# A change to a kernel

A Trainium2 kernel in Tile. Each change is traced through the code before it is run; then its result is given, and at the end why.

## The inputs

From the reference program:

~~~python
D_MODEL = 2048
BATCH = 1
SEQ = 256
DEPTH = 2
MIX_WIDTH = D_MODEL
DN_HEADS = 8
DN_HEAD_DIM = (MIX_WIDTH // 2) // DN_HEADS
DN_WIDTH = DN_HEADS * DN_HEAD_DIM
CONV_K = 4
CHUNK = 64
AT_HEAD_DIM = 64
AT_Q_HEADS = (MIX_WIDTH - DN_WIDTH) // AT_HEAD_DIM
AT_KV_HEADS = 2
AT_WIDTH = AT_Q_HEADS * AT_HEAD_DIM
AT_KV_WIDTH = AT_KV_HEADS * AT_HEAD_DIM
WINDOW = 128
ROPE_THETA = 10000.0
COL_SIZES = (3 * DN_WIDTH, DN_WIDTH, DN_HEADS, DN_HEADS, AT_WIDTH, AT_KV_WIDTH, AT_KV_WIDTH)
IN_COLS = 3 * DN_WIDTH + DN_WIDTH + 2 * DN_HEADS + AT_WIDTH + 2 * AT_KV_WIDTH
FFN_DIM = ((8 * D_MODEL + 3 * 256 - 1) // (3 * 256)) * 256
N_MOD = 6
EPS = 1e-6
kernel_name = "hybrid_deltanet_swa_sink_adaln_block"
_drawn_inputs = setup_inputs
def setup_inputs(seed: int = 0) -> dict:
    key = jax.random.key(seed)
    ks = jax.random.split(key, 20)
    f32 = jnp.float32
    nrm = lambda k, shp, s: jax.random.normal(k, shp, f32) * s
    return {
        "x": nrm(ks[0], (BATCH, SEQ, D_MODEL), 1.0),
        "c": nrm(ks[1], (BATCH, D_MODEL), 1.0),
        "ln_mix": 1.0 + nrm(ks[2], (DEPTH, D_MODEL), 0.02),
        "ln_ffn": 1.0 + nrm(ks[3], (DEPTH, D_MODEL), 0.02),
        "w_ada": nrm(ks[4], (DEPTH, D_MODEL, N_MOD * D_MODEL), D_MODEL ** -0.5),
        "b_ada": nrm(ks[5], (DEPTH, N_MOD * D_MODEL), 0.02),
        "w_in": nrm(ks[6], (DEPTH, D_MODEL, IN_COLS), D_MODEL ** -0.5),
        "dn_conv_w": nrm(ks[7], (DEPTH, CONV_K, 3 * DN_WIDTH), CONV_K ** -0.5),
        "dn_a_log": jnp.log(jax.random.uniform(ks[8], (DEPTH, DN_HEADS), f32, 1.0, 16.0)),
        "dn_dt_bias": jnp.log(jnp.expm1(jax.random.uniform(ks[9], (DEPTH, DN_HEADS), f32, 0.001, 0.1))),
        "dn_norm_w": 1.0 + nrm(ks[10], (DEPTH, DN_HEAD_DIM), 0.02),
        "attn_sinks": nrm(ks[11], (DEPTH, AT_Q_HEADS), 0.5),
        "w_out": nrm(ks[12], (DEPTH, MIX_WIDTH, D_MODEL), MIX_WIDTH ** -0.5),
        "w_gate_up": nrm(ks[13], (DEPTH, D_MODEL, 2 * FFN_DIM), D_MODEL ** -0.5),
        "w_down": nrm(ks[14], (DEPTH, FFN_DIM, D_MODEL), FFN_DIM ** -0.5),
        "ln_final": 1.0 + nrm(ks[15], (D_MODEL,), 0.02),
    }
def setup_inputs(seed=0):
    import zlib
    import numpy as np
    out = dict(_drawn_inputs(seed))
    spreads = {}
    factors = {'ln_mix': 3.748,
     'ln_ffn': 3.098,
     'dn_norm_w': 6.136,
     'attn_sinks': 42.515,
     'ln_final': 7.824}
    for name, (base, spread) in spreads.items():
        noise = np.random.default_rng([zlib.crc32(name.encode()), seed]).standard_normal(out[name].shape)
        drawn = base * np.exp(spread * noise) if base else spread * noise
        out[name] = __import__('jax').numpy.asarray(drawn.astype(out[name].dtype))
    for name, factor in factors.items():
        out[name] = (out[name] * factor).astype(out[name].dtype)
    return out
~~~

## The kernel

This version passes the check below. Parts that the changes do not touch are left out, as marked.

~~~python
import numpy as np
import concourse.bass as bass
import concourse.tile as tile
from concourse import mybir
F32 = mybir.dt.float32
F32R = mybir.dt.float32r
AF = mybir.ActivationFunctionType
ALU = mybir.AluOpType
PSUM = bass.MemoryType.PSUM
D, T, L, H, NH, FT = 2048, 256, 2, 8, 16, 44
KT = D // 128
NF, NB = 11, 4
EPS = 1e-6
LEVELS = (1, 2, 4, 8, 16, 32, 64)
NEG = -1e30
class Cols:
    def __init__(self):
        self.n, self.at = 0, {}
    def add(self, name, n):
        self.at[name] = (self.n, n)
        self.n += n
# ... lines 22 to 31 left out
def constants():
# ... lines 33 to 45 left out
    return np.concatenate([np.asarray(out[k], np.float32) for k in CONST.at], 1)
class Build:
    def __init__(self, tc, sb, ps):
        self.tc, self.nc, self.sb, self.ps = tc, tc.nc, sb, ps
        self.k = 0
    def t(self, tag, shape, dt=F32, bufs=None):
        self.k += 1
        return self.sb.tile(shape, dt, tag=tag, name=f"{tag}_{self.k}", bufs=bufs)
    def big(self):
        self.k += 1
        return self.ps.tile([128, 512], F32, tag="pm", name=f"pm_{self.k}", bufs=3)
# ... lines 57 to 62 stand in the diff
        self.b, self.units, self.got = b, [], {}
        self.loaded = self.used = 0
    def add(self, src, n):
        self.units.append((src, n))
    def load(self, upto):
        b = self.b
        while self.loaded < min(upto, len(self.units)):
            src, n = self.units[self.loaded]
            w = b.t("w", [128, 1024], bufs=4)
            b.nc.sync.dma_start(out=w[:, : n * 128], in_=src)
            self.got[self.loaded] = [w, []]
            self.loaded += 1
    def split(self, u, part):
        if u >= len(self.units):
            return
        self.load(u + 1)
        b, n = self.b, self.units[u][1]
        w, parts = self.got[u]
        if len(parts) > part:
            return
        lo, hi = 4 * part, min(n, 4 * part + 4)
        if hi <= lo:
            return
        wh = b.t("wh", [128, 4, 128], F32R, bufs=8)
        wl = b.t("wl", [128, 4, 128], F32R, bufs=8)
        wv = w[:, lo * 128 : hi * 128].rearrange("p (k c) -> p k c", c=128)
        b.nc.scalar.copy(out=wh[:, : hi - lo, :], in_=wv)
        b.nc.vector.tensor_tensor(
            out=wl[:, : hi - lo, :], in0=wv, in1=wh[:, : hi - lo, :].bitcast(F32), op=ALU.subtract
        )
        parts.append((wh, wl))
    def pair(self, u, k):
        wh, wl = self.got[u][1][k // 4]
        return wh[:, k % 4, :], wl[:, k % 4, :]
def trunk(tc, xT, bada, crow, par, con, w_in, w_ba, w_ada, w_out, w_gu, w_dn, out):
    nc = tc.nc
    with (
        tc.tile_pool(name="sb", bufs=1) as sb,
        tc.tile_pool(name="ps", bufs=1, space=PSUM) as ps,
# ... lines 102 to 112 stand in the diff
        nc.sync.dma_start(out=cn, in_=con)
        def P(name, lo=0, hi=None):
            a, n = PAR.at[name]
            return pr[:, a + lo : a + (n if hi is None else hi)]
        def C(name):
            a, n = CONST.at[name]
            return cn[:, a : a + n]
# ... lines 120 to 127 stand in the diff
        W = Weights(b)
        for l in range(L):
            for i in range(42):
                for u in range(2):
                    W.add(w_in[l, i][:, u * 1024 : u * 1024 + 1024], 8)
            for half in range(2):
                for c in range(KT):
                    W.add(w_out[l, half, c // 2][:, (c % 2) * 1024 : (c % 2) * 1024 + 1024], 8)
            for nb in range(NB):
                for f in range(NF):
                    for g in range(2):
                        for u in range(2):
                            W.add(w_gu[l, nb * NF + f, g][:, u * 1024 : u * 1024 + 1024], 8)
                for k in range(KT):
                    W.add(w_dn[l, nb, k][:, 0:768], 6)
                    W.add(w_dn[l, nb, k][:, 768:1408], 5)
        per_layer = len(W.units) // L
        for i in range(4):
            cv = cs[:, i * 512 : i * 512 + 512]
            th = b.t("kq", [128, 512], bufs=2)
            nc.scalar.activation(out=th, in_=cv, func=AF.Tanh, scale=0.5)
            nc.vector.tensor_scalar(out=th, in0=th, scalar1=0.5, scalar2=0.5, op0=ALU.mult, op1=ALU.add)
            nc.vector.tensor_tensor(out=cv, in0=th, in1=cv, op=ALU.mult)
        class Ada:
            def __init__(self):
                self.todo = [
                    (l, m, k, i) for l in range(L) for m in (1, 0, 2, 4, 3, 5) for k in range(KT) for i in range(2)
                ]
                self.pos = {it: n for n, it in enumerate(self.todo)}
# ... lines 157 to 164 stand in the diff
                    if u < uu:
                        return lo_n + int((n - lo_n) * (u - lo_u) / (uu - lo_u) + 0.999)
                    lo_n, lo_u = n, uu
                return lo_n
            def load(self, tag="wada", unit=0):
                l, m, k, i = self.todo[self.nload]
                w = b.t(tag, [128, 1024], bufs=4 if tag == "w" else 3)
                nc.sync.dma_start(out=w, in_=w_ada[l, m, k][:, i * 1024 : i * 1024 + 1024])
                self.tiles[self.nload] = (w, unit)
                self.nload += 1
            def compute(self, eng):
                l, m, k, i = self.todo[self.ndone]
# ... lines 177 to 228 stand in the diff
            wh, wl = wp
            nc.tensor.matmul(q, wh, a[:, 0, :], start=first, stop=False)
            nc.tensor.matmul(q, wh, a[:, 1, :], start=False, stop=False)
            nc.tensor.matmul(q, wl, a[:, 0, :], start=False, stop=last)
        def gemm(acts):
            q = b.big()[:, 0:T]
            n, done = len(acts), 0
            while done < n:
                u = W.used
# ... lines 238 to 262 stand in the diff
                    W.split(u + 4 + k // 8, k // 4 % 2)
                    W.load(u + 4 + k // 4)
            for v in range(4):
                W.got.pop(u + v)
            W.used += 4
            W.load(W.used + W.AHEAD)
# ... lines 269 to 285 stand in the diff
            else:
                nc.vector.tensor_tensor(out=sums[key], in0=sums[key], in1=sq, op=ALU.add)
        def rms(key):
            s = sums[key]
# ... lines 290 to 296 stand in the diff
            dg = b.t("do", [128, 2, 128], bufs=2)
            for tb in range(2):
                nc.vector.tensor_scalar(out=dg[:, tb, :], in0=ident, scalar1=r[:, tb : tb + 1], scalar2=None, op0=ALU.mult)
            q2 = b.small()
            nc.tensor.matmul(q2[:, 0:T], ones, dg.rearrange("p a c -> p (a c)"), start=True, stop=True)
            rb = b.t("ry", [128, T], bufs=2)
# ... lines 303 to 308 stand in the diff
            for v in range(4):
                for part in range(2):
                    W.split(W.used + v, part)
            hs = []
            def make():
                for k in range(KT):
                    y = b.t("th", [128, T], bufs=2)
                    nc.vector.scalar_tensor_tensor(
                        out=y, in0=x[:, k, :], scalar=g[:, k : k + 1], in1=rb, op0=ALU.mult, op1=ALU.mult
                    )
                    a = act_tile()
                    s1 = M(l, sh, k, k + 1)
                    nc.scalar.activation(out=a[:, 0, :], in_=y, func=AF.Identity, bias=s1)
                    nc.vector.scalar_tensor_tensor(
                        out=a[:, 1, :], in0=y, scalar=s1, in1=a[:, 0, :].bitcast(F32), op0=ALU.add, op1=ALU.subtract
                    )
# ... lines 325 to 345 stand in the diff
                    nc.tensor.matmul(
# ... lines 347 to 368 stand in the diff
            nc.vector.tensor_tensor(out=s2, in0=s, in1=s, op=ALU.mult)
            nc.vector.tensor_scalar(out=y, in0=s2, scalar1=2.0 / 15, scalar2=2.0 / 13, op0=ALU.mult, op1=ALU.add)
# ... lines 371 to 411 stand in the diff
            ss, sms = [b.small() for _ in range(2)], []
            for lo, hi, k0, k1 in ((0, 128, 0, 128), (128, 384, 0, 256)):
                for hh in range(2):
                    at = slice(hh * 64, hh * 64 + 64)
# ... lines 416 to 421 stand in the diff
                for tb, lo, hi in SPANS:
                    ma = C("amask")[:, 128:256] if tb == 0 else C("amask")
                    nc.vector.tensor_tensor_reduce(
                        out=sm[:, lo:hi], in0=s[:, lo:hi], in1=ma, scale=1.0, scalar=-3e38,
                        op0=ALU.add, op1=ALU.max, accum_out=mx[:, tb : tb + 1],
                    )
                nm = b.t("anm", [128, 2], bufs=2)
# ... lines 429 to 434 stand in the diff
                    nc.scalar.activation(
                        out=sm[:, lo:hi], in_=sm[:, lo:hi], func=AF.Exp, bias=nm[:, tb : tb + 1], scale=0.125,
# ... lines 437 to 456 stand in the diff
                o0, o1 = (pv[:, tb * 128 + hh * 64 : tb * 128 + hh * 64 + 64] for tb in range(2))
# ... lines 458 to 487 stand in the diff
        for s in LEVELS:
# ... lines 489 to 516 stand in the diff
                nc.vector.tensor_tensor_reduce(
                    out=junk, in0=src, in1=ident, scale=1.0, scalar=4 * EPS, op0=ALU.mult, op1=ALU.add,
                    accum_out=sk[:, tb : tb + 1],
                )
            sc = b.t("sc", [128, 2], bufs=2)
            nc.vector.reciprocal(out=sc, in_=sk)
# ... lines 523 to 533 stand in the diff
            )
            MT = B[:, 0, :]
# ... lines 536 to 548 stand in the diff
                    src = ident if s == 1 else Wi[:, blk * 128 : blk * 128 + 128]
# ... lines 550 to 555 stand in the diff
                )
# ... lines 557 to 575 stand in the diff
                        )
                for blk in range(2):
                    bs = slice(blk * 128, blk * 128 + 128)
# ... lines 579 to 584 stand in the diff
                        out=we, in0=we, in1=qu[:, 128:256].rearrange("p (m b) -> p m b", b=s), op=ALU.add
# ... lines 586 to 661 stand in the diff
            nc.vector.tensor_scalar(out=t_, in0=P(f"norm_w{l}"), scalar1=0.5, scalar2=None, op0=ALU.mult)
            nw.append(t_)
# ... lines 664 to 731 stand in the diff
            nc.vector.scalar_tensor_tensor(
                out=y, in0=x[:, k, :], scalar=P("ln_final", k, k + 1), in1=rb, op0=ALU.mult, op1=ALU.mult
            )
            nc.sync.dma_start(out=out[k], in_=y)
def kernel(**inputs):
    import concourse.bacc as bacc
    from concourse.bass_utils import run_bass_kernel_spmd
    a = {k: np.asarray(v) for k, v in inputs.items()}
    cc = np.ascontiguousarray
    def col(v):
        return v.reshape(-1, 128).T
# ... lines 743 to 745 left out
    for l in range(L):
# ... lines 747 to 775 left out
    args = [nc.dram_tensor(n, v.shape, mybir.dt.from_np(v.dtype), kind="ExternalInput").ap() for n, v in ins.items()]
    args.append(nc.dram_tensor("out", (KT, 128, T), F32, kind="ExternalOutput").ap())
# ... lines 778 to 782 left out
~~~

## The check

Each version is built for the chip and then run in the instruction-level simulator with its race detector on. The run must end, and the outputs must be finite and agree with the reference within bounds. A version can fail by a data race, a semaphore race, a deadlock, NaN or inf, wrong values, a read of memory that it has not written, or a refusal by the build. The simulator fills memory that was never written with NaN and refuses most reads of bytes that still belong to an earlier tile. Tile gives a tile its slot at its first write; tiles of one tag take their slots in the order in which the code first writes them, while other ready work may be reordered; a deadlock over slots is found when the kernel is built.

## Change 1, to the kernel above

~~~diff
--- before.py
+++ after.py
@@ -57,6 +57,35 @@
     def small(self):
         self.k += 1
         return self.ps.tile([128, 512], F32, tag="psm", name=f"psm_{self.k}", bufs=5)
+P_, V_ = "P", "V"
+class Steps:
+    def __init__(self):
+        self.live = []
+    def add(self, gen, phase=V_, wait=1):
+        item = [gen, phase, wait]
+        self.live.append(item)
+        return item
+    def run(self, phase):
+        for item in list(self.live):
+            if item[1] != phase:
+                continue
+            if item[2] > 0:
+                item[2] -= 1
+                continue
+            try:
+                r = next(item[0])
+            except StopIteration:
+                self.live.remove(item)
+                continue
+            item[1], item[2] = r if isinstance(r, tuple) else (r, 0)
+    def tick(self, between=None):
+        self.run(P_)
+        if between:
+            between()
+        self.run(V_)
+    def drain(self):
+        while self.live:
+            self.tick()
 class Weights:
     AHEAD, SPLIT = 6, 2
     def __init__(self, b):
@@ -102,11 +131,14 @@
         tc.manual_schedule(),
     ):
         b = Build(tc, sb, ps)
+        S = Steps()
         pr = b.t("par", [128, PAR.n])
         cn = b.t("con", [128, CONST.n])
         x = b.t("x", [128, KT, T])
         cs = b.t("cs", [128, D])
+        mod = b.t("mod", [128, L, 96])
         nc.sync.dma_start(out=cs, in_=crow)
+        nc.sync.dma_start(out=mod, in_=bada)
         nc.sync.dma_start(out=pr, in_=par)
         nc.sync.dma_start(out=x[:, 0:8, :], in_=xT[:, 0:8, :])
         nc.sync.dma_start(out=x[:, 8:16, :], in_=xT[:, 8:16, :])
@@ -120,8 +152,6 @@
         ident, triX, ls = C("ident"), C("triX"), C("ls")
         tri, ones = triX[:, 0:128], triX[:, 128:256]
         one = ones[:, 0:1]
-        mod = b.t("mod", [128, L, 96])
-        nc.sync.dma_start(out=mod, in_=bada)
         half_c = b.t("halfc", [128, 2, 2])
         nc.vector.memset(half_c[:, 0, :], 0.5)
         nc.vector.memset(half_c[:, 1, :], -0.5)
@@ -157,8 +187,7 @@
                 self.nload = self.ndone = 0
                 self.tiles = {}
                 e = lambda l, u: l * per_layer + u - 8
-                self.due = [(64, 0), (96, e(0, 84)), (160, e(0, 116)), (192, e(0, 160)), (256, e(1, 0)),
-                            (288, e(1, 84)), (352, e(1, 116)), (384, e(1, 160))]
+                self.due = [(64, 0), (160, e(0, 116)), (192, e(0, 160)), (288, e(1, 0)), (352, e(1, 116)), (384, e(1, 160))]
             def want(self, u):
                 lo_n, lo_u = self.due[0]
                 for n, uu in self.due[1:]:
@@ -177,52 +206,40 @@
                 w, _ = self.tiles.pop(self.ndone)
                 self.ndone += 1
                 if i == 0:
-                    self.part = b.t("n2", [128, 2], bufs=3)
-                ci, pi = cs[:, i * 1024 : i * 1024 + 1024], self.part[:, i : i + 1]
+                    self.part = b.t("n2", [128, 2], bufs=4)
+                part = self.part
+                ci, pi = cs[:, i * 1024 : i * 1024 + 1024], part[:, i : i + 1]
                 if eng == "dve":
                     nc.vector.tensor_tensor_reduce(
                         out=w, in0=w, in1=ci, scale=1.0, scalar=0.0, op0=ALU.mult, op1=ALU.add, accum_out=pi
                     )
                 else:
                     nc.gpsimd.tensor_tensor(out=w, in0=w, in1=ci, op=ALU.mult)
-                    yield
+                    yield V_, 3
                     nc.scalar.activation(out=w, in_=w, func=AF.Copy, accum_out=pi)
+                    yield V_, 1
                 if i == 1:
-                    at, part = m * 16 + k, self.part
+                    at = m * 16 + k
                     nc.vector.scalar_tensor_tensor(
                         out=mod[:, l, at : at + 1], in0=part[:, 0:1], scalar=part[:, 1:2],
                         in1=mod[:, l, at : at + 1], op0=ALU.add, op1=ALU.add,
                     )
-            def run(self, gen):
-                for _ in gen:
-                    pass
             def through(self, l, m):
                 last = self.pos[l, m, KT - 1, 1]
                 while self.ndone <= last:
                     if self.nload == self.ndone:
                         self.load()
-                    self.run(self.compute("dve"))
-            def unit(self, u, tick):
-                if tick == 0:
+                    for _ in self.compute("dve"):
+                        pass
+            def unit(self, u, t, ffn):
+                if t == 0:
                     n = min(self.want(u + 3), len(self.todo))
                     while self.nload < n and self.nload - self.ndone < 3:
                         self.load(unit=u)
-                elif self.nload > self.ndone and self.tiles[self.ndone][1] <= u - 2:
-                    eng = "dve" if (self.ndone // 2) % 3 == 2 else "pool"
-                    gen = self.compute(eng)
-                    if next(gen, 0) is None:
-                        bg.insert(0, gen)
+                elif t == 2 and self.nload > self.ndone and self.tiles[self.ndone][1] <= u - 2:
+                    S.add(self.compute("dve" if ffn and (self.ndone // 2) % 2 else "pool"), wait=0)
         ada = Ada()
-        bg = []
-        def tick(width=2):
-            for gen in list(bg[:width]):
-                try:
-                    next(gen)
-                except StopIteration:
-                    bg.remove(gen)
-        def drain(until=None):
-            while bg and (until is None or until in bg):
-                tick()
+        phase = {"ffn": False}
         def M(l, m, lo=0, hi=16):
             return mod[:, l, m * 16 + lo : m * 16 + hi]
         def mm3(q, wp, a, first, last):
@@ -238,25 +255,23 @@
                 m = W.units[u][1]
                 W.split(u, 0)
                 W.split(u, 1)
-                for part in range(2):
-                    W.split(u + W.SPLIT, part)
-                    if part:
+                for t in range((m + 1) // 2):
+                    ada.unit(u, t, phase["ffn"])
+                    if t == 2:
                         W.load(u + W.AHEAD + 1)
-                    ada.unit(u, part)
-                    for k in range(4 * part, min(m, 4 * part + 4)):
+                    S.tick((lambda: W.split(u + W.SPLIT, t // 2)) if t in (0, 2) else None)
+                    for k in range(2 * t, min(m, 2 * t + 2)):
+                        while acts[done + k] is None:
+                            S.tick()
                         mm3(q, W.pair(u, k), acts[done + k], done + k == 0, done + k == n - 1)
-                    tick()
                 W.got.pop(u)
                 W.used += 1
                 done += m
             return q
-        def gemm_pair(acts):
+        def gemm_pair(make):
             qs = [b.big()[:, 0:T] for _ in range(2)]
             u = W.used
-            for v in range(4):
-                for part in range(2):
-                    W.split(u + v, part)
-            for k, a in enumerate(acts()):
+            for k, a in enumerate(make()):
                 for i in range(2):
                     mm3(qs[i], W.pair(u + 2 * i + k // 8, k % 8), a, k == 0, k == KT - 1)
                 if k % 4 == 3:
@@ -269,17 +284,19 @@
             return qs
         def act_tile():
             return b.t("act", [128, 2, T], F32R, bufs=31)
-        def split_act(src):
+        def split_act(src, outs, at):
             a = act_tile()
             nc.scalar.copy(out=a[:, 0, :], in_=src)
+            yield V_
             nc.vector.tensor_tensor(out=a[:, 1, :], in0=src, in1=a[:, 0, :].bitcast(F32), op=ALU.subtract)
-            return a
+            outs[at] = a
         def power(out, in_, which):
             nc.gpsimd.tensor_tensor(out=out, in0=in_, in1=half_c[:, which, :], op=ALU.pow)
         sums = {}
         def square_in(key, k):
             sq = b.t("th", [128, T], bufs=2)
             nc.scalar.activation(out=sq, in_=x[:, k, :], func=AF.Square)
+            yield V_
             if k == 0:
                 sums[key] = b.t("sacc", [128, T], bufs=1)
                 nc.vector.tensor_copy(out=sums[key], in_=sq)
@@ -290,7 +307,7 @@
             q = b.small()
             for tb in range(2):
                 nc.tensor.matmul(q[:, tb : tb + 1], s[:, tb * 128 : (tb + 1) * 128], one, start=True, stop=True)
-            m = b.t("n2", [128, 2], bufs=3)
+            m = b.t("n2", [128, 2], bufs=4)
             nc.vector.tensor_scalar(out=m, in0=q[:, 0:2], scalar1=1.0 / D, scalar2=EPS, op0=ALU.mult, op1=ALU.add)
             r = b.t("n2r", [128, 2], bufs=2)
             power(r, m, 1)
@@ -303,6 +320,7 @@
             nc.scalar.copy(out=rb, in_=q2[:, 0:T])
             return rb
         def normed(key, ln, l, sh, sc):
+            S.drain()
             g = b.t("gain", [128, 16], bufs=2)
             nc.vector.scalar_tensor_tensor(out=g, in0=M(l, sc), scalar=1.0, in1=ln, op0=ALU.add, op1=ALU.mult)
             rb = rms(key)
@@ -325,21 +343,24 @@
                     hs.append(a)
                     yield a
             return hs, make
-        def add_x(q, gt, k):
+        def add_x(q, gt, k, key=None):
             nc.vector.scalar_tensor_tensor(
                 out=x[:, k, :], in0=q, scalar=gt[:, k : k + 1], in1=x[:, k, :], op0=ALU.mult, op1=ALU.add
             )
+            if key:
+                yield V_
+                yield from square_in(key, k)
         def betas(l, hs, got):
             w = b.t("cv", [128, 16, 16], bufs=4)
             nc.sync.dma_start(out=w, in_=w_ba[l])
-            yield
-            yield
+            yield V_, 5
             ws = b.t("kq", [128, 16, 2, 16], F32R, bufs=2)
             nc.scalar.copy(out=ws[:, :, 0, :], in_=w)
+            yield V_
             nc.vector.tensor_tensor(out=ws[:, :, 1, :], in0=w, in1=ws[:, :, 0, :].bitcast(F32), op=ALU.subtract)
-            yield
             ba = b.t("ba", [128, 2, 16], bufs=1)
             for tb in range(2):
+                yield P_
                 q = b.small()
                 for k in range(KT):
                     at = slice(tb * 128, (tb + 1) * 128)
@@ -347,22 +368,25 @@
                         q[:, 0:32], hs[k][:, 0, at], ws[:, k, :, :].rearrange("p a c -> p (a c)"), start=k == 0, stop=False
                     )
                     nc.tensor.matmul(q[:, 0:16], hs[k][:, 1, at], ws[:, k, 0, :], start=False, stop=k == KT - 1)
+                yield V_
                 lo = b.t("balo", [128, 16], bufs=1)
                 nc.scalar.copy(out=lo, in_=q[:, 16:32])
+                yield V_
                 nc.vector.tensor_tensor(out=ba[:, tb, :], in0=q[:, 0:16], in1=lo, op=ALU.add)
-                yield
+            yield V_
             beta = b.t("beta", [128, 2, 8], bufs=2)
             nc.scalar.activation(out=beta, in_=ba[:, :, 0:8], func=AF.Tanh, scale=0.5)
-            nc.vector.tensor_scalar(out=beta, in0=beta, scalar1=0.5, scalar2=0.5, op0=ALU.mult, op1=ALU.add)
             na = b.t("nega", [128, 8], bufs=1)
             nc.scalar.activation(out=na, in_=P(f"a_log{l}"), func=AF.Exp)
-            nc.vector.tensor_scalar(out=na, in0=na, scalar1=-1.0, scalar2=None, op0=ALU.mult)
             v, u, s, s2, y = (b.t(n, [128, 2, 8], bufs=1) for n in ("sp_v", "sp_u", "sp_s", "sp_s2", "sp_y"))
             for tb in range(2):
                 nc.vector.tensor_tensor(out=v[:, tb, :], in0=ba[:, tb, 8:16], in1=P(f"dt{l}"), op=ALU.add)
             nc.vector.scalar_tensor_tensor(out=u, in0=v, scalar=-1.0, in1=v, op0=ALU.mult, op1=ALU.max)
+            yield V_
             nc.scalar.activation(out=u, in_=u, func=AF.Exp, scale=-1.0)
-            yield
+            nc.vector.tensor_scalar(out=beta, in0=beta, scalar1=0.5, scalar2=0.5, op0=ALU.mult, op1=ALU.add)
+            nc.vector.tensor_scalar(out=na, in0=na, scalar1=-1.0, scalar2=None, op0=ALU.mult)
+            yield V_
             nc.vector.tensor_scalar(out=s, in0=u, scalar1=2.0, scalar2=None, op0=ALU.add)
             nc.vector.reciprocal(out=s, in_=s)
             nc.vector.tensor_tensor(out=s, in0=s, in1=u, op=ALU.mult)
@@ -371,41 +395,57 @@
             for n in (11, 9, 7, 5, 3, 1):
                 nc.vector.tensor_tensor(out=y, in0=y, in1=s2, op=ALU.mult)
                 nc.vector.tensor_scalar(out=y, in0=y, scalar1=2.0 / n, scalar2=None, op0=ALU.add)
+                if n in (9, 5):
+                    yield V_
             nc.vector.tensor_tensor(out=y, in0=y, in1=s, op=ALU.mult)
             g = b.t("g", [128, 2, 8], bufs=2)
             nc.vector.scalar_tensor_tensor(out=g, in0=v, scalar=0.0, in1=y, op0=ALU.max, op1=ALU.add)
             for tb in range(2):
                 nc.vector.tensor_tensor(out=g[:, tb, :], in0=g[:, tb, :], in1=na, op=ALU.mult)
             got += [beta, g]
-        def rope(q):
+        def rope(q, res):
             xs = b.t("cv", [128, T], bufs=4)
+            y = b.t("ry", [128, T], bufs=2)
+            nc.vector.tensor_tensor(out=y, in0=q, in1=C("cos"), op=ALU.mult)
             for i in range(4):
                 nc.scalar.copy(out=xs[i * 32 : i * 32 + 32, :], in_=q[(i ^ 1) * 32 : (i ^ 1) * 32 + 32, :])
-            y = b.t("ry", [128, T], bufs=2)
-            nc.vector.tensor_tensor(out=y, in0=q, in1=C("cos"), op=ALU.mult)
+                if i == 1:
+                    yield V_
+            yield V_
             nc.gpsimd.tensor_tensor(out=xs, in0=xs, in1=C("sin"), op=ALU.mult)
+            yield V_, 1
             nc.vector.tensor_tensor(out=y, in0=y, in1=xs, op=ALU.add)
-            return y
+            res.append(y)
         def kv_heads(l, qk, qv, got):
             vT = b.t("cv", [128, T], bufs=4)
             nc.scalar.copy(out=vT, in_=qv)
-            k = rope(qk)
+            res = []
+            yield from rope(qk, res)
+            k = res[0]
+            yield P_
+            v = b.t("av", [128, 2, 128], bufs=1)
+            q = b.small()
+            for tb in range(2):
+                nc.tensor.transpose(q[:, tb * 128 : tb * 128 + 128], vT[:, tb * 128 : tb * 128 + 128], ident)
+            yield V_
+            kks = []
             for n in range(2):
                 kk = b.t("ak", [128, T], bufs=2)
                 for hh in range(2):
                     nc.scalar.copy(out=kk[hh * 64 : hh * 64 + 64, :], in_=k[n * 64 : n * 64 + 64, :])
-                got.append(kk)
-            yield
-            v = b.t("av", [128, 2, 128], bufs=1)
-            q = b.small()
-            for tb in range(2):
-                nc.tensor.transpose(q[:, tb * 128 : tb * 128 + 128], vT[:, tb * 128 : tb * 128 + 128], ident)
-            nc.scalar.copy(out=v.rearrange("p a c -> p (a c)"), in_=q[:, 0:256])
+                kks.append(kk)
+            nc.vector.tensor_copy(out=v.rearrange("p a c -> p (a c)"), in_=q[:, 0:256])
             ns = b.t("nsink", [128, 16], bufs=2)
             nc.vector.tensor_scalar(out=ns, in0=P(f"sink{l}"), scalar1=-1.0, scalar2=None, op0=ALU.mult)
-            got += [v, ns]
+            got += kks + [v, ns]
         SPANS = ((0, 0, 128), (1, 128, 384))
         def attention(l, j, q, kv, outs):
+            res = []
+            yield from rope(q, res)
+            while len(kv) < 4 or (j and outs[j - 1] is None):
+                yield P_
+            yield P_
+            q = res[0]
             kk, v, ns = kv[j // 4], kv[2], kv[3]
             vh = v[:, :, (j // 4) * 64 : (j // 4) * 64 + 64]
             rd = b.t("ard", [128, 2, 2], bufs=2)
@@ -416,6 +456,7 @@
                     c0 = min(lo, 128)
                     nc.tensor.matmul(ss[hh][:, lo:hi], q[at, c0 : c0 + 128], kk[at, k0:k1], start=True, stop=True)
             for hh in range(2):
+                yield V_
                 h, s = 2 * j + hh, ss[hh]
                 sm = b.t("w3", [128, 384], bufs=5)
                 mx = b.t("amx", [128, 2], bufs=2)
@@ -429,6 +470,11 @@
                 nc.vector.tensor_scalar(
                     out=nm, in0=mx, scalar1=-0.125, scalar2=ns[:, h : h + 1], op0=ALU.mult, op1=ALU.min
                 )
+                sms.append((sm, nm))
+            for hh in range(2):
+                yield V_
+                sm, nm = sms[hh]
+                h = 2 * j + hh
                 den = b.t("aden", [128, 2], bufs=2)
                 es = b.t("aes", [128, 2], bufs=2)
                 for tb, lo, hi in SPANS:
@@ -437,20 +483,21 @@
                         accum_out=den[:, tb : tb + 1],
                     )
                 nc.scalar.activation(out=es, in_=nm, func=AF.Exp, bias=P(f"sink{l}", h, h + 1))
-                sms.append((sm, den, es))
-            yield
+                sms[hh] = (sm, den, es)
             pts = []
             for hh in range(2):
+                yield P_
                 sm, den, es = sms[hh]
-                nc.vector.tensor_tensor(out=den, in0=den, in1=es, op=ALU.add)
-                nc.vector.reciprocal(out=rd[:, :, hh], in_=den)
                 qt = b.small()
                 for i in range(3):
                     nc.tensor.transpose(qt[:, i * 128 : i * 128 + 128], sm[:, i * 128 : i * 128 + 128], ident)
+                yield V_
+                nc.vector.tensor_tensor(out=den, in0=den, in1=es, op=ALU.add)
+                nc.vector.reciprocal(out=rd[:, :, hh], in_=den)
                 pt = b.t("w3", [128, 384], bufs=5)
                 nc.scalar.copy(out=pt, in_=qt[:, 0:384])
                 pts.append(pt)
-            yield
+            yield P_
             pv = b.small()
             for hh in range(2):
                 pt = pts[hh]
@@ -458,30 +505,44 @@
                 nc.tensor.matmul(o0, pt[:, 0:128], vh[:, 0, :], start=True, stop=True)
                 nc.tensor.matmul(o1, pt[:, 128:256], vh[:, 0, :], start=True, stop=False)
                 nc.tensor.matmul(o1, pt[:, 256:384], vh[:, 1, :], start=False, stop=True)
+            yield V_
             o = b.t("do", [128, 4, 64], bufs=2)
             nc.vector.tensor_tensor(
                 out=o, in0=pv[:, 0:256].rearrange("p (a c) -> p a c", c=64),
                 in1=rd.rearrange("p a c -> p (a c)").unsqueeze(2).to_broadcast([128, 4, 64]), op=ALU.mult,
             )
-            yield
+            yield P_
             of = o.rearrange("p a c -> p (a c)")
             qo = b.small()
             for tb in range(2):
                 nc.tensor.transpose(qo[:, tb * 128 : tb * 128 + 128], of[:, tb * 128 : tb * 128 + 128], ident)
-            outs[j] = split_act(qo[:, 0:T])
+            yield V_
+            got = [None]
+            yield from split_act(qo[:, 0:T], got, 0)
+            outs[j] = got[0]
         def twice_silu(out, y):
             th = b.t("th", [128, T], bufs=2)
             nc.scalar.activation(out=th, in_=y, func=AF.Tanh, scale=0.5)
+            yield V_
             nc.vector.scalar_tensor_tensor(out=out, in0=th, scalar=1.0, in1=y, op0=ALU.add, op1=ALU.mult)
-        def conv_silu(l, out, q, ct):
+        def conv_silu(l, out, q, ct, st, name):
             cw = P(f"conv{l}", ct * 4, ct * 4 + 4)
             y = b.t("cv", [128, T], bufs=4)
             nc.scalar.activation(out=y, in_=q, func=AF.Copy, scale=cw[:, 3:4])
+            yield V_
             for d in (1, 2, 3):
                 nc.vector.scalar_tensor_tensor(
                     out=y[:, d:], in0=q[:, : T - d], scalar=cw[:, 3 - d : 4 - d], in1=y[:, d:], op0=ALU.mult, op1=ALU.add
                 )
-            twice_silu(out, y)
+                if d == 2:
+                    yield V_
+            yield V_
+            yield from twice_silu(out, y)
+            st[name] = out
+        def gate(q, st):
+            z = b.t("z", [128, T], bufs=2)
+            yield from twice_silu(z, q)
+            st["z"] = z
         def pairs(ap, s):
             return ap.rearrange("p (m two b) -> p m two b", two=2, b=s)
         ytl = {}
@@ -489,28 +550,36 @@
             ytl[s] = b.t(f"Y{s}", [128, 256])
             nc.gpsimd.memset(ytl[s], 0.0)
         def delta(l, h, st, outs):
+            while len(st["bg"]) < 2:
+                yield V_
             beta, g = st["bg"]
             gt = b.t("w3", [128, 384], bufs=5)
             nc.gpsimd.tensor_scalar(out=gt[:, 0:256], in0=triX, scalar1=g[:, 0, h : h + 1], scalar2=None, op0=ALU.mult)
             nc.gpsimd.tensor_scalar(out=gt[:, 256:384], in0=tri, scalar1=g[:, 1, h : h + 1], scalar2=None, op0=ALU.mult)
-            yield
+            yield P_, 3
             qe = b.small()
             nc.tensor.matmul(qe[:, 0:256], ls, gt[:, 0:256], start=True, stop=False)
             nc.tensor.matmul(qe[:, 128:256], ones, gt[:, 256:384], start=False, stop=True)
             nc.tensor.matmul(qe[:, 256:384], ls, gt[:, 256:384], start=True, stop=True)
+            yield V_
             E = b.t("w3", [128, 384], bufs=5)
             nc.scalar.activation(out=E, in_=qe[:, 0:384], func=AF.Exp)
+            yield V_
             ed = E.rearrange("p (a c) -> p a c", c=128)
             for i in (0, 2):
-                nc.gpsimd.tensor_tensor(out=ed[:, i, :], in0=ed[:, i, :], in1=tri, op=ALU.mult)
-            yield
-            while "q" not in st:
-                yield
+                nc.gpsimd.affine_select(
+                    out=ed[:, i, :], in_=ed[:, i, :], pattern=[[1, 128]], compare_op=ALU.is_ge, fill=0.0,
+                    base=0, channel_multiplier=-1,
+                )
+            while "q" not in st or "k" not in st or (h > 1 and outs[h - 2] is None):
+                yield P_
+            yield P_
             kq = st["kq"]
             g1, g2 = b.small(), b.small()
             kqf = kq.rearrange("p a c -> p (a c)")
             nc.tensor.matmul(g1, kq[:, 0, 0:128], kqf, start=True, stop=True)
             nc.tensor.matmul(g2[:, 0:256], kq[:, 0, 128:256], kq[:, :, 128:256], start=True, stop=True)
+            yield V_
             sk = b.t("sk", [128, 2], bufs=2)
             junk = b.t("junk", [128, 128], bufs=2)
             for tb, src in ((0, g1[:, 0:128]), (1, g2[:, 0:128])):
@@ -523,11 +592,13 @@
             nc.vector.tensor_tensor(out=sc, in0=sc, in1=beta[:, :, h], op=ALU.mult)
             rk = b.t("rk", [128, 2], bufs=2)
             power(rk, sk, 0)
+            yield V_
             B = b.t("B", [128, 2, 384], bufs=2)
             nc.vector.scalar_tensor_tensor(
                 out=B[:, :, 0:256], in0=g1.rearrange("p (a c) -> p a c", a=2), scalar=sc[:, 0:1],
                 in1=E[:, 0:256].unsqueeze(1).to_broadcast([128, 2, 256]), op0=ALU.mult, op1=ALU.mult,
             )
+            yield V_
             nc.vector.scalar_tensor_tensor(
                 out=B[:, :, 256:384], in0=g2[:, 0:256].rearrange("p (a c) -> p a c", a=2), scalar=sc[:, 1:2],
                 in1=E[:, 256:384].unsqueeze(1).to_broadcast([128, 2, 128]), op0=ALU.mult, op1=ALU.mult,
@@ -536,13 +607,10 @@
             U = b.t("U", [128, 256], bufs=2)
             Wi = b.t("W", [128, 256], bufs=2)
             U3, MT3 = U.rearrange("p (a c) -> p a c", a=2), MT.rearrange("p (a c) -> p a c", a=3)
-            for blk in range(2):
-                nc.gpsimd.affine_select(
-                    out=U3[:, blk, :], in_=MT3[:, 2 * blk, :], pattern=[[1, 128]], compare_op=ALU.is_equal, fill=0.0,
-                    base=-1, channel_multiplier=-1,
-                )
-            yield
+            ident2 = ident.unsqueeze(1).to_broadcast([128, 2, 128])
+            sq, qn, V = None, None, None
             for s in LEVELS:
+                yield P_
                 Y = ytl[s]
                 qy = b.small()
                 for blk in range(2):
@@ -550,6 +618,13 @@
                     nc.tensor.matmul(
                         qy[:, blk * 64 : blk * 64 + 64], MT3[:, 2 * blk, :], pairs(src, s)[:, :, 0, :], start=True, stop=True
                     )
+                yield V_
+                if s == 1:
+                    for blk in range(2):
+                        nc.gpsimd.affine_select(
+                            out=U3[:, blk, :], in_=MT3[:, 2 * blk, :], pattern=[[1, 128]], compare_op=ALU.is_equal,
+                            fill=0.0, base=-1, channel_multiplier=-1,
+                        )
                 nc.vector.tensor_tensor(
                     out=pairs(Y, s)[:, :, 0, :], in0=qy[:, 0:128].rearrange("p (m b) -> p m b", b=s),
                     in1=C(f"m{s}").unsqueeze(2).to_broadcast([128, 128 // s, s]), op=ALU.mult,
@@ -557,19 +632,18 @@
                 if s == 1:
                     nc.vector.tensor_tensor(
                         out=Wi.rearrange("p (a c) -> p a c", a=2), in0=Y.rearrange("p (a c) -> p a c", a=2),
-                        in1=ident.unsqueeze(1).to_broadcast([128, 2, 128]), op=ALU.add,
-                    )
+                        in1=ident2, op=ALU.add,
+                    )
+                    yield V_
                     nc.vector.scalar_tensor_tensor(
-                        out=U3, in0=U3, scalar=C("ev"), in1=ident.unsqueeze(1).to_broadcast([128, 2, 128]),
-                        op0=ALU.mult, op1=ALU.add,
-                    )
-                    yield
+                        out=U3, in0=U3, scalar=C("ev"), in1=ident2, op0=ALU.mult, op1=ALU.add,
+                    )
                     continue
-                yield
+                yield P_
                 qu = b.small()
-                for blk in range(2):
-                    bs = slice(blk * 128, blk * 128 + 128)
-                    if s < 64:
+                if s < 64:
+                    for blk in range(2):
+                        bs = slice(blk * 128, blk * 128 + 128)
                         nc.tensor.matmul(
                             qu[:, 128 + blk * 64 : 192 + blk * 64], U[:, bs], pairs(Y[:, bs], s)[:, :, 0, :],
                             start=True, stop=True,
@@ -579,6 +653,20 @@
                     nc.tensor.matmul(
                         qu[:, blk * 64 : blk * 64 + 64], Y[:, bs], pairs(U[:, bs], s)[:, :, 1, :], start=True, stop=True
                     )
+                if s == 16:
+                    for tb in range(2):
+                        nc.tensor.matmul(
+                            qu[:, 256 + tb : 257 + tb], sq[:, tb * 128 : tb * 128 + 128], one, start=True, stop=True
+                        )
+                if s == 8:
+                    while "v" not in st:
+                        yield P_
+                    vT = st["v"]
+                    for tb in range(2):
+                        nc.tensor.transpose(
+                            qu[:, 256 + tb * 128 : 384 + tb * 128], vT[:, tb * 128 : tb * 128 + 128], ident
+                        )
+                yield V_
                 if s < 64:
                     we = pairs(Wi, s)[:, :, 0, :]
                     nc.vector.tensor_tensor(
@@ -586,76 +674,82 @@
                     )
                 uo = pairs(U, s)[:, :, 1, :]
                 nc.vector.tensor_tensor(out=uo, in0=uo, in1=qu[:, 0:128].rearrange("p (m b) -> p m b", b=s), op=ALU.add)
-                yield
+                if s == 4:
+                    nc.vector.tensor_scalar(out=rk, in0=rk, scalar1=0.25, scalar2=None, op0=ALU.mult)
                 if s == 8:
-                    while "v" not in st:
-                        yield
-                    sq = b.t("cv", [128, T], bufs=4)
-                    nc.scalar.activation(out=sq, in_=kq[:, 1, :], func=AF.Square)
-                    vT = st["v"]
-                    qv = b.small()
-                    for tb in range(2):
-                        nc.tensor.transpose(qv[:, tb * 128 : tb * 128 + 128], vT[:, tb * 128 : tb * 128 + 128], ident)
-                    nc.vector.tensor_scalar(out=rk, in0=rk, scalar1=0.25, scalar2=None, op0=ALU.mult)
                     V = b.t("V", [128, 2, 128], bufs=2)
                     for tb in range(2):
                         nc.scalar.activation(
-                            out=V[:, tb, :], in_=qv[:, tb * 128 : tb * 128 + 128], func=AF.Copy, scale=rk[:, tb : tb + 1]
+                            out=V[:, tb, :], in_=qu[:, 256 + tb * 128 : 384 + tb * 128], func=AF.Copy,
+                            scale=rk[:, tb : tb + 1],
                         )
+                    sq = b.t("cv", [128, T], bufs=4)
+                    nc.scalar.activation(out=sq, in_=kq[:, 1, :], func=AF.Square)
                 if s == 16:
-                    qn_ = b.small()
-                    for tb in range(2):
-                        nc.tensor.matmul(
-                            qn_[:, tb : tb + 1], sq[:, tb * 128 : tb * 128 + 128], one, start=True, stop=True
-                        )
                     qn = b.t("qn", [128, 2], bufs=2)
                     nc.vector.tensor_scalar(
-                        out=qn, in0=qn_[:, 0:2], scalar1=32 * EPS, scalar2=128 * EPS * EPS, op0=ALU.mult, op1=ALU.add
+                        out=qn, in0=qu[:, 256:258], scalar1=32 * EPS, scalar2=128 * EPS * EPS, op0=ALU.mult, op1=ALU.add
                     )
             y = b.t("dy", [128, 2, 128], bufs=2)
+            yield P_
             q1 = b.small()
             nc.tensor.matmul(q1[:, 0:128], U[:, 0:128], V[:, 0, :], start=True, stop=True)
+            yield V_
             nc.scalar.copy(out=y[:, 0, :], in_=q1[:, 0:128])
-            yield
+            yield P_
             q1 = b.small()
             nc.tensor.matmul(q1[:, 0:128], MT[:, 128:256], y[:, 0, :], start=True, stop=True)
+            yield V_
             nc.vector.tensor_tensor(out=V[:, 1, :], in0=V[:, 1, :], in1=q1[:, 0:128], op=ALU.subtract)
-            yield
+            yield P_
             q2 = b.small()
             nc.tensor.matmul(q2[:, 0:128], U[:, 128:256], V[:, 1, :], start=True, stop=True)
+            yield V_
             nc.scalar.copy(out=y[:, 1, :], in_=q2[:, 0:128])
-            yield
+            yield P_
             I = B[:, 1, :]
             qo = b.small()
             nc.tensor.matmul(qo[:, 0:128], I[:, 0:128], y[:, 0, :], start=True, stop=True)
             nc.tensor.matmul(qo[:, 128:256], I[:, 128:256], y[:, 0, :], start=True, stop=False)
             nc.tensor.matmul(qo[:, 128:256], I[:, 256:384], y[:, 1, :], start=False, stop=True)
+            yield V_
             so = b.t("so", [128, 2], bufs=2)
             for tb in range(2):
                 junk = b.t("junk", [128, 128], bufs=2)
                 nc.scalar.activation(
                     out=junk, in_=qo[:, tb * 128 : tb * 128 + 128], func=AF.Square, accum_out=so[:, tb : tb + 1]
                 )
+            yield V_
             nc.vector.scalar_tensor_tensor(out=so, in0=so, scalar=1.0 / 128, in1=qn, op0=ALU.mult, op1=ALU.add)
             f = b.t("f", [128, 2], bufs=2)
             power(f, so, 1)
-            yield
+            yield V_, 1
             o = b.t("do", [128, 2, 128], bufs=2)
             for tb in range(2):
                 nc.scalar.activation(
                     out=o[:, tb, :], in_=qo[:, tb * 128 : tb * 128 + 128], func=AF.Copy, scale=f[:, tb : tb + 1]
                 )
-            yield
-            while "z" not in st or (h == H - 1 and not st.get("end")):
-                yield
+            yield P_
+            while "z" not in st or (h == H - 1 and "end" not in st):
+                yield P_
             qt = b.small()
             for tb in range(2):
                 nc.tensor.transpose(qt[:, tb * 128 : tb * 128 + 128], o[:, tb, :], ident)
+            yield V_
             y2 = b.t("dn", [128, T], bufs=2)
             nc.vector.scalar_tensor_tensor(
                 out=y2, in0=qt[:, 0:T], scalar=nw[l], in1=st["z"], op0=ALU.mult, op1=ALU.mult
             )
-            outs[h] = split_act(y2)
+            yield V_
+            yield from split_act(y2, outs, h)
+        def swiglu(qg, qu, mids, f):
+            sg = b.t("th", [128, T], bufs=2)
+            nc.scalar.activation(out=sg, in_=qg, func=AF.Silu)
+            yield V_
+            md = b.t("dn", [128, T], bufs=2)
+            nc.vector.tensor_tensor(out=md, in0=qu, in1=sg, op=ALU.mult)
+            yield V_
+            yield from split_act(md, mids, f)
         nw = []
         for l in range(L):
             t_ = b.t(f"nw{l}", [128, 1])
@@ -664,68 +758,55 @@
         for n in range(6):
             ada.load("wada" if n % 2 else "w")
         for k in range(KT):
-            square_in("m0", k)
+            for _ in square_in("m0", k):
+                pass
         for n in range(64):
-            ada.run(ada.compute("dve"))
+            for _ in ada.compute("dve"):
+                pass
             if ada.nload < 64:
                 ada.load("wada" if ada.nload % 2 else "w")
         W.load(4)
         for l in range(L):
+            phase["ffn"] = False
             ada.through(l, 0)
             hs, make = normed(f"m{l}", P(f"ln_mix{l}"), l, 0, 1)
             qk, qv = gemm_pair(make)
             kv, bgs = [], []
-            bg += [kv_heads(l, qk, qv, kv), betas(l, hs, bgs)]
+            S.add(kv_heads(l, qk, qv, kv))
+            S.add(betas(l, hs, bgs))
             at_out, dn_out = [None] * 8, [None] * 8
             for j in range(8):
-                q = gemm(hs)
-                if j == 0:
-                    while len(kv) < 4:
-                        tick()
-                bg.append(attention(l, j, rope(q), kv, at_out))
+                S.add(attention(l, j, gemm(hs), kv, at_out))
             for h in range(H):
+                while h > 1 and dn_out[h - 2] is None:
+                    S.tick()
                 kq = b.t("kq", [128, 2, T], bufs=2)
-                st = {"kq": kq}
-                conv_silu(l, kq[:, 0, :], gemm(hs), 8 + h)
-                while len(bgs) < 2:
-                    tick()
-                st["bg"] = bgs
-                bg.append(delta(l, h, st, dn_out))
-                conv_silu(l, kq[:, 1, :], gemm(hs), h)
-                st["q"] = True
+                st = {"kq": kq, "bg": bgs}
+                S.add(conv_silu(l, kq[:, 0, :], gemm(hs), 8 + h, st, "k"))
+                S.add(delta(l, h, st, dn_out))
+                S.add(conv_silu(l, kq[:, 1, :], gemm(hs), h, st, "q"))
                 vT = b.t("cv", [128, T], bufs=4)
-                conv_silu(l, vT, gemm(hs), 16 + h)
-                st["v"] = vT
-                z = b.t("z", [128, T], bufs=2)
-                twice_silu(z, gemm(hs))
-                st["z"] = z
+                S.add(conv_silu(l, vT, gemm(hs), 16 + h, st, "v"))
+                S.add(gate(gemm(hs), st))
             st["end"] = True
             ada.through(l, 2)
-            while any(o is None for o in at_out):
-                tick()
             for k in range(KT):
-                add_x(gemm(at_out), M(l, 2), k)
-            drain()
+                S.add(add_x(gemm(at_out), M(l, 2), k))
             for k in range(KT):
-                add_x(gemm(dn_out), M(l, 2), k)
-                square_in(f"f{l}", k)
+                S.add(add_x(gemm(dn_out), M(l, 2), k, f"f{l}"))
             ada.through(l, 3)
             hs, make = normed(f"f{l}", P(f"ln_ffn{l}"), l, 3, 4)
+            phase["ffn"] = True
             for nb in range(NB):
-                mids = []
+                mids = [None] * NF
                 for f in range(NF):
                     qs = gemm_pair(make) if nb == f == 0 else [gemm(hs) for _ in range(2)]
-                    sg = b.t("th", [128, T], bufs=2)
-                    nc.scalar.activation(out=sg, in_=qs[0], func=AF.Silu)
-                    md = b.t("dn", [128, T], bufs=2)
-                    nc.vector.tensor_tensor(out=md, in0=qs[1], in1=sg, op=ALU.mult)
-                    mids.append(split_act(md))
+                    S.add(swiglu(*qs, mids, f))
                 if nb == 0:
                     ada.through(l, 5)
                 for k in range(KT):
-                    add_x(gemm(mids), M(l, 5), k)
-                    if nb == NB - 1:
-                        square_in(f"m{l + 1}", k)
+                    S.add(add_x(gemm(mids), M(l, 5), k, f"m{l + 1}" if nb == NB - 1 else None))
+        S.drain()
         rb = rms(f"m{L}")
         for k in range(KT):
             y = b.t("th", [128, T], bufs=2)
~~~

### Trace

1. Hunks in order.
- `Steps`: generator scheduler with P and V phases, `tick`, `drain`.
- `mod` and its DMA move ahead of `par`.
- `due` drops four points and adds one; `compute` yields `V_, 3` and `V_, 1`; `n2` goes to 4 buffers; `unit` starts work at `t == 2`.
- `gemm` ticks once per two k-steps, and `W.load` moves ahead of the part-1 split; `gemm_pair` loses its opening loop of splits.
- `split_act`, `square_in`, `add_x`, `betas`, `rope`, `kv_heads`, `attention`, `conv_silu`, `gate`, `delta` and `swiglu` become staged (tags `act`, `th`, `cv`, `ry`, `w3`, `psm`, `pm`).
- `delta`: masks by `affine_select`; V transposes and q norms share `qu`.
- The main loop uses `S.add`; `drain` sits in `normed` and before the last `rms`.

2. Does `Steps` keep order? `run` walks a copy of `live`. A plain yield gives wait 0, so a V step after a P step runs in the same tick. A default item has wait 1: it starts on its second V run. The lambda over `t` is called at once.

3. `gemm_pair` without its opening splits: `normed` still runs `W.split(W.used + v, part)` for v = 0..3, 8 `wh` tiles for 8 slots. Nothing consumes W units between it and the pair.

4. Weight loads: at unit u, tiles u+2..u+5 fill the 4 `w` slots. At t = 2 the DMA for u+6 is written before `W.split(u + W.SPLIT, 1)`, the last reader of u+2. Can this lock? The DMA waits on the sync queue. The copy and subtract for u+2 need data loaded long before and a `wh` slot, and live halves are at most 6 of 8. Nothing they need lies behind that DMA, so there is no cycle.

5. `wada`, 3 slots: `ndone` rises when a pool item starts at t = 2, but its activation comes four V runs later, at t = 2 of the next unit. At t = 0 between them a fourth tile's DMA may be written. It too waits only for Pool and ACT work; the ACT work ahead includes a split of u+2, already loaded. Likely no cycle here either.

6. Is `part[:, 0:1]` written before the final add? Both halves of a pair have the same `ndone // 2`, hence one engine within a phase, and equal waits keep them ordered. At the switch to ffn, `S.drain()` has emitted the pool half. `through` computes with DVE at once, which would overtake a pending pool half, so it must find nothing to do. Layer 0: `want` grows 96 over 108 units. The first load is at u = 4 and about one compute per unit follows from u = 6, so at u = 83 about 138 are done, against 96 needed for m = 2. By u = 115 about 167 are done, against 160. `want` is 192 by u = 149 and `through(0, 5)` comes at unit 160. `per_layer` is 420, so 288 is due at 412, before layer 1 starts. The later points 528 and 572 lie before 536 and 580. Every `through` in the loop is empty.

7. `ry`, 2 slots, in attention. Number ticks from the first `gemm(hs)`, 8 per gemm. `kv_heads` starts at V2 and fills `kv` at V7. Attention j writes its y at V(10+8j). Attention 0 reads at P15, sets `outs[0]` at V23; attention 1 leaves its loop at P24 and reads at P25; generally P(15+10j). y_j needs y_{j-2} read: 10j-5 against 10+8j. For j = 7 that is P65 against V66. It holds by one tick; at j = 7 only y_6 is still live.

8. PSUM. `pm`, 3 slots: `kv_heads` holds two until T3 while gemm 0 has the third; `add_x` reads in the second V run of the next gemm; swiglu reads gate and up in runs 2 and 3, before the next-but-one gemm. `psm`, 5 slots: attention holds two across T15..T16, delta two (`g1`, `g2`). Delta 0 runs from T74 to T114 and attention 7 ends at V93; delta 1 has its Gram tiles at P120. The peak is three. Together 8 banks.

9. Other tags. `w3`: two `sm`, `gt`, `E` make 4 of 5. `cv`: vT, xs and w make 3 at T2. `kq`: a third tile waits for `dn_out[h - 2]`. `ytl` is shared by deltas, but delta 0's levels span T91..T104 and delta 1's start after T120. `act`: 16 hs + 8 + 7 = 31, and head 7 is held by `"end" not in st` until the last `gemm(hs)` has been emitted; its slot comes from a finished hs.

10. Python loops: `delta` needs q, k, v, z, each set by an already added item or by a later gemm in the same head. `gemm` ticks while an act is None; all at_out and mids producers are in `live`. Head 7 gets "end" before any gemm over `dn_out`. No endless wait.

11. Values. The `affine_select` with `base=0, channel_multiplier=-1` and `is_ge` keeps column ≥ partition. `tri`'s definition is in omitted lines; `ls` against `triX` as a cumulative decay fits that triangle. `U3` is filled in the s = 1 V step and scaled in the next, before the s = 2 matmul. `rk` gets 0.25 at s = 4, used at s = 8, once. `sq` is written at s = 8 and read at s = 16. `qu` columns 256..511 stay within the bank's 512 fp32. PSUM clears of written bits act on a whole bank, as the Trainium skill's PSUM page says; every group in `qu` is a single start-and-stop matmul or transpose, so cleared bits lose nothing.

12. `add_x` with `square_in`: add, square and accumulate fall in V runs 2, 3 and 4; the next k is added 4 ticks later, so k = 0 creates `sums` first. `normed` drains before `rms`, and the last `rms` has its own drain. GpSimd touches only SBUF tiles in the new code; the new `v` copy from PSUM is on VectorE, which may read it.

13. Weighing: no certain fault appears. The riskiest access is the `ry` reuse of attention 7, closed by `q = res[0]` being consumed at P65 before V66. Next are the DMAs written ahead of their slot's last reader, which form no cycle between queues. The forecast is a pass, with remaining doubt over slot handling under `manual_schedule()`.

Verdict before the run: it passes the check (chance of passing: 74 in 100).

### Result

The version passed the check.

## Why change 1 passed

A near version deadlocked:

~~~text
DeadlockException: Deadlock detected!
Tile wada_443_1695 (needed by I-1696, InstDMACopy from kernel.py::201) is waiting for a slot of tag 'wada' of pool 'sb' (bufs=3); all of that tag's slots are held by wada_381_1468, wada_401_1538, wada_418_1615.
Tile aden_450_1717 (needed by I-1719, InstActivation from kernel.py::482) is waiting for a slot of tag 'aden' of pool 'sb' (bufs=2); all of that tag's slots are held by aden_446_1701, aden_448_1706.
If the tiles on a line above must be live at the same time, raise bufs= for their tag or give some of them another tag.
  line 858, in kernel: with tile.TileContext(nc) as tc:
~~~

From that version to this one:

~~~diff
--- before.py
+++ after.py
@@ -443,8 +443,7 @@
             res = []
             yield from rope(q, res)
-            while len(kv) < 4 or (j and outs[j - 1] == "wait"):
+            while len(kv) < 4 or (j and outs[j - 1] is None):
                 yield P_
             yield P_
-            outs[j] = "wait"
             q = res[0]
             kk, v, ns = kv[j // 4], kv[2], kv[3]
@@ -780,4 +779,6 @@
                 S.add(attention(l, j, gemm(hs), kv, at_out))
             for h in range(H):
+                while h > 1 and dn_out[h - 2] is None:
+                    S.tick()
                 kq = b.t("kq", [128, 2, T], bufs=2)
                 st = {"kq": kq, "bg": bgs}
~~~

The easiest place to break was the handover between attention generators. Each keeps two `aden` tiles from the `AF.Exp` steps until the `den` add and reciprocal, and `bufs=2` fits only one generator. The line `while len(kv) < 4 or (j and outs[j - 1] is None)` keeps generator j out until j-1 has finished its split.

The near version tested `outs[j - 1] == "wait"`, and set that mark only after leaving the loop and yielding once more. A generator not yet admitted therefore looked finished. With ticks counted from 1, attention 5 tests at V54 while attention 4 marks itself at P55, so both start at P55.

Their Exp steps take `aden` at V57 (two tiles) and again at V58. That fits `aden_446`, `aden_448` and the refused `aden_450`, two counts apart because `es` lies between.

Likely cycle: at tick 59 the DVE subtract of `W.split` precedes the releasing `den` add. It needs an ACT copy queued behind I-1719. The `wada` DMA likely waits for a Copy activation behind I-1719 too.

Slot capacity decides, by the code and the message. The new head gate is not named in the message.

On a chip. No chip run of this version is shown, and a pass in the simulator leaves that open.

The trace in hindsight. The forecast was right, but the deciding risk was not closed by name: no step counts `aden`. Step 7 did count the serialising wait correctly (P24, P25, period 10), yet used it only for `ry`; step 13 then names `ry` as riskiest.

False details: step 1, "drops four points and adds one": three go, 96, 256 and 288 at `e(1, 84)`, and 288 at `e(1, 0)` is added. Step 12, "the next k is added 4 ticks later": that fits `dn_out`; the `mids` gemm has units of 6 and 5, so 3 + 3 = 6 ticks. Step 5, "at t = 2 of the next unit": that fits units of 4 ticks; in the 3-tick units of the `mids` gemms the fourth V run is at t = 0 of the unit after the next. None of these decides the outcome.

Step 11 rested on omitted lines for `tri`. The pass settles, for the checker, the doubts over DMA order and `manual_schedule()`.

To carry over. When generators share small-buffer tags in a manual schedule, check that the admission test also blocks a successor whose predecessor has not yet started, and count every tag that one generator holds across steps, small statistics tiles included.
